# Model trunk: feed-forward, recurrent and differential attention layers with cached keys

A Trainium2 kernel in Tile, and a series of changes to it. Each change is traced through the code, then its result is given.

The kernel carries 544 token columns (512 sequence tokens and 32 request tokens) through feed-forward, recurrent and attention layers. Each fp32 operand of `product` and `mm3` is split into a rounded high part and a low remainder, and the two accumulate partial products of those parts in PSUM. The feed-forward input product uses seven products on half-size blocks, whose summed operands lie in `xgh`, `xgl` and `F["e"]`. Rotated keys are spilled to the DRAM tiles `kscr`, and `load_head` reads them back per head into `kst` for the score matmuls in `s1`. Semaphores derived from tile accesses order engines and DMAs, and a tile waits at its first write until a slot of its tag is released.

## The inputs

The reference program's inputs, by name, type and shape:

~~~text
x_prompt: float32 [1, 512, 1024]
x_sample: float32 [8, 4, 1024]
p_prompt: float32 [2, 1, 512, 256]
p_sample: float32 [2, 8, 4, 256]
cache_k: float32 [20, 128, 16, 64]
cache_v: float32 [20, 128, 8, 128]
page_table: int32 [8, 2]
state_conv: float32 [1, 8, 3, 1024]
state_rglru: float32 [1, 8, 1024]
ffn1_norm: float32 [2, 1024]
ffn1_w_gu: float32 [2, 1024, 5632]
ffn1_w_down: float32 [2, 2816, 1024]
mix_norm: float32 [2, 1024]
rg_w_in: float32 [1, 1024, 2048]
rg_conv_w: float32 [1, 4, 1024]
rg_conv_b: float32 [1, 1024]
rg_w_a: float32 [1, 8, 128, 128]
rg_b_a: float32 [1, 1024]
rg_w_i: float32 [1, 8, 128, 128]
rg_b_i: float32 [1, 1024]
rg_lambda: float32 [1, 1024]
rg_w_out: float32 [1, 1024, 1024]
kv_norm: float32 [1024]
w_kv: float32 [1024, 2048]
attn_w_q: float32 [1, 1024, 1024]
lambda_q1: float32 [1, 64]
lambda_k1: float32 [1, 64]
lambda_q2: float32 [1, 64]
lambda_k2: float32 [1, 64]
attn_subln: float32 [1, 128]
attn_w_o: float32 [1, 1024, 1024]
ffn2_norm: float32 [2, 1024]
ffn2_w_gu: float32 [2, 1024, 5632]
ffn2_w_down: float32 [2, 2816, 1024]
ple_norm: float32 [2, 1024]
ple_w_gate: float32 [2, 1024, 1024]
ple_w_proj: float32 [2, 256, 1024]
final_norm: float32 [1024]
~~~

## The kernel

This version passes the check below. Parts that the changes do not touch are left out, as marked.

~~~python
import math
from contextlib import ExitStack
import concourse.bass as bass
import concourse.tile as tile
from concourse import mybir
from concourse._compat import with_exitstack
F32 = mybir.dt.float32
F32R = mybir.dt.float32r
I32 = mybir.dt.int32
AF = mybir.ActivationFunctionType
OP = mybir.AluOpType
AX = mybir.AxisListType
PSUM = bass.MemoryType.PSUM
DRAM = bass.MemoryType.DRAM
P = 128
D = 1024
KC = D // P
SEQ = 512
DB = 8
DS = 4
NS = DB * DS
T = SEQ + NS
TA = 256
TB = T - TA
TH = T // 2
P0 = 512 - TA
FF = 2816
FC = FF // P
PAGE = 128
NPG = 2
NH = 8
HD = 64
CW = 4
EPS = 1e-6
LAM0 = 0.8 - 0.6 * math.exp(-0.3)
NEG = -3.0e38
DOWN = ((0, 8), (8, 15), (15, 22))
UE = 3 + SEQ + DB * (CW - 1 + DS)
VEC = {}
# ... lines 40 to 50 left out
NVEC = _vec_layout()
CST = {}
# ... lines 53 to 58 left out
NCST = _cst_layout()
@with_exitstack
def trunk_kernel(ctx: ExitStack, tc: tile.TileContext, I, O):
    nc = tc.nc
    pe, dve, act, pool, sp = nc.tensor, nc.vector, nc.scalar, nc.gpsimd, nc.sync
    cp = ctx.enter_context(tc.tile_pool(name="cp", bufs=1))
    wp = ctx.enter_context(tc.tile_pool(name="wp", bufs=3))
    npool = ctx.enter_context(tc.tile_pool(name="np", bufs=2))
    dram = ctx.enter_context(tc.tile_pool(name="dr", bufs=1, space=DRAM))
    psbox = [None]
    def open_pool(name, **kw):
        cm = tc.tile_pool(name=name, reuse_waits="tile", **kw)
        return cm.__enter__(), lambda: cm.__exit__(None, None, None)
    vec = cp.tile([P, NVEC], F32, name="vec")
    x = cp.tile([P, KC, T], F32, name="x")
    class Halves:
        def __init__(self, name):
            self.name = name
            self.parts = [self.part(0), self.part(1)]
        def part(self, q, dtype=F32R):
            return cp.tile([P, KC // 2, T], dtype, tag=f"{self.name}{q}", name=self.name)
        def __getitem__(self, key):
            p, k, t = key
            return self.parts[k // 4][p, k % 4, t]
    xgh, xgl = Halves("xgh"), Halves("xgl")
    ones = cp.tile([P, P], F32, name="ones")
    onesr = cp.tile([P, P], F32R, name="onesr")
    ident = cp.tile([P, P], F32, name="ident")
    knew = cp.tile([P, KC, NS], F32, name="knew")
    spc = cp.tile([P, KC], F32, name="spc")
    spm = cp.tile([P, KC], F32, name="spm")
    lamv = cp.tile([P, 2], F32, name="lamv")
    crow = cp.tile([P, 1], F32, name="crow")
    gsub = cp.tile([P, 1], F32, name="gsub")
    smallc = cp.tile([P, 4], F32, name="smallc")
    smallt = cp.tile([P, 1], F32, name="smallt")
    idx = cp.tile([P, DB * NPG], I32, name="idx")
    SYNC = mybir.DependencyInfo(mybir.DependencyClass.Sync, mybir.DependencyReason.DATA)
    def v(name, k=0):
        at, _ = VEC[name]
        return vec[:, at + k : at + k + 1]
    def vs(name):
        at, n = VEC[name]
        return vec[:, at : at + n]
    def cst(name):
        at, n = CST[name]
        return I["cst"][:, at : at + n]
    kscr = [dram.tile([2, 2, 32, 4, SEQ], F32R, name=f"kscr{j}") for j in range(4)]
    qscr = [dram.tile([2, 2, P, SEQ], F32R, name=f"qscr{j}") for j in range(4)]
    vscr = dram.tile([2, 4, P, D], F32R, name="vscr")
    xscr = dram.tile([P, KC, T], F32, name="xscr")
    vnscr = dram.tile([NS, D], F32, name="vnscr")
    steps = []
    units, keeps, raw, ready = [], [], {}, {}
    def add_unit(unit, keep=None):
        units.append(unit)
        keeps.append(keep)
        return len(units) - 1
    def add(unit, fn, hold=0, keep=None):
        if unit is not None:
            add_unit(unit, keep)
        steps.append((unit, fn, hold, keep))
    waiting = []
    def later(fn, delay=1):
        waiting.append([delay, fn])
    def flush():
        for w in waiting[:]:
            w[0] -= 1
            if w[0] <= 0:
                waiting.remove(w)
                w[1]()
# ... lines 130 to 132 left out
    def load_unit():
# ... lines 134 to 139 left out
        t = wp.tile([P, 1024], F32, tag="raw", name="raw")
# ... lines 141 to 143 left out
    def split_unit():
        u = units[at["split"]]
        if isinstance(u, dict):
            ready[at["split"]] = u["split"]()
            at["split"] += 1
            return
        t, cols = raw.pop(at["split"])
        if keeps[at["split"]]:
            h, lo = keeps[at["split"]](cols)
        else:
            h = wp.tile([P, 1024], F32R, tag="wh", name="wh")
            lo = wp.tile([P, 1024], F32R, tag="wl", name="wl")
        done_by[at["split"]] = (split_adding if at["split"] in slow else split)(h[:, :cols], lo[:, :cols], t[:, :cols])
        ready[at["split"]] = h, lo
        at["split"] += 1
    def new_ps(name="ps"):
        return psbox[0].tile([P, 1024], F32, tag="ps", name=name)
    HALF = ((P0, 512, 0, TA), (512, 512 + TB, TA, T))
    def mm3(ps, wh, wl, ks, ah, al, first=True, last=True, halves=HALF):
        n = len(ks)
        for q, (wc, k) in enumerate(ks):
# ... lines 165 to 170 left out
    def body(ps):
        return ps[:, P0 : P0 + T]
    def split(hi, lo, src, eng=dve):
        first = act.copy(hi, src)
        eng.tensor_tensor(lo, src, hi.bitcast(F32), op=OP.subtract)
        return first
    def split_adding(hi, lo, src):
        first = act.copy(hi, src)
        act.activation(lo, hi.bitcast(F32), AF.Copy, scale=-1.0)
        pool.dma_start(lo.bitcast(F32), src, accum_op=OP.add)
        return first
    def split_gain(hi, lo, src, g):
        act.activation(hi, src, AF.Copy, scale=g)
        dve.scalar_tensor_tensor(lo, src, g, hi.bitcast(F32), op0=OP.mult, op1=OP.subtract)
    def cdma(out, in_, eng=sp):
        eng.dma_start(out.bitcast(F32), in_.bitcast(F32))
    def rsqrt_small(y, var):
        yi = y.bitcast(I32)
        n, nb = var.shape
        t = npool.tile([P, 17], F32, tag="rs_t", name="rs_t")[:n, :nb]
        h = npool.tile([P, 17], F32, tag="rs_h", name="rs_h")[:n, :nb]
# ... lines 192 to 200 left out
    def rsqrt_rows(out, ss, n, count, tr=None):
        nb = n // 32
        np_ = out.shape[0]
        if ss is not None:
            tr = npool.tile([P, T], F32, tag="tr", name="tr", bufs=1)[:, :n]
            for a, t0, t1 in ss if isinstance(ss, list) else [(ss, 0, n)]:
                dve.transpose(tr[:, t0:t1], a)
        var = npool.tile([P, 17], F32, tag="rs_v", name="rs_v")[:np_, :nb]
        y = npool.tile([P, 17], F32, tag="rs_y", name="rs_y")[:np_, :nb]
# ... lines 210 to 214 left out
    def square_in(m, eng=None):
        if m == 0:
            norm["acc"] = npool.tile([P, T], F32, tag="acc", name="acc", bufs=1)
            act.activation(norm["acc"], x[:, 0, :], AF.Square)
        else:
            sq = npool.tile([P, T], F32, tag="sq", name="sq", bufs=1)
# ... lines 221 to 223 left out
    def norm_split():
        if not norm["old"]:
            return
        hi = npool.tile([P, T], F32R, tag="sq", name="acch", bufs=1)
        lo = npool.tile([P, T], F32R, tag="tr", name="accl", bufs=1)
        split(hi, lo, norm["acc"])
        norm["parts"] = hi, lo
    def norm_sums(sums=None):
        if not norm["old"]:
            return
# ... lines 234 to 240 left out
    def norm_chain():
# ... lines 242 to 244 left out
        rb = npool.tile([P, T], F32, tag="rb", name="rb", bufs=1)
        norm["ins"] = rsqrt_rows(rb, [(out, t0, t1) for out, (_, _, t0, t1) in zip(norm["sums"], HALF)], T, D)
        norm["rb"] = rb
    def norm_done():
        norm_split()
        norm_sums()
        norm_chain()
    def squares_sum(k):
        for out, (_, _, t0, t1) in zip(norm["sums"], HALF):
            pe.matmul(out, ones, norm["squares"][:, k, t0:t1], start=k == 0, stop=k == KC - 1)
    def x_ready(m, gain, hi=None, lo=None):
        hi, lo = (xgh, xgl) if hi is None else (hi, lo)
        split_gain(hi[:, m, :], lo[:, m, :], x[:, m, :], v(gain, m))
        square_in(m)
    F = {}
    def operands_begin():
        F["op"], F["closeo"] = open_pool("ffno", bufs=1)
        F["e"] = [F["op"].tile([P, KC // 2, 3, TH], F32R, name=f"e{s}") for s in "hl"]
    def weights_begin():
        F["r"], F["closer"] = open_pool("ffnr", bufs=3)
    def temps_begin(**kw):
        F["w"], F["closew"] = open_pool("ffnw", bufs=2, **kw)
    def operand_main(m, gain):
        xm = x[:, m, :]
        if m < KC // 2:
            u = (F.get("w") or F["tmp"]).tile([P, T], F32, tag="t2", name="u", bufs=2 if F.get("w") else 1)
            act.copy(u[:, :TH], xm[:, :TH])
            dve.tensor_tensor(u[:, TH:], xm[:, :TH], xm[:, TH:], op=OP.subtract)
            xm = u
        split_gain(xgh[:, m, :], xgl[:, m, :], xm, v(gain, m))
    def operand_more(m, gain):
        k = m - KC // 2
        pp = F.get("w") or F["tmp"]
        bk = pp.tile([P, T], F32, tag="t1", name="bk")
        bm = pp.tile([P, T], F32, tag="t2", name="bm", bufs=2 if F.get("w") else 1)
        e = pp.tile([P, 3, TH], F32, tag="cc", name="e", bufs=2 if F.get("w") else 1)
        act.activation(bk, x[:, k, :], AF.Copy, scale=v(gain, k))
        act.activation(bm, x[:, m, :], AF.Copy, scale=v(gain, m))
        dve.tensor_tensor(e[:, 0], bm[:, TH:], bk[:, TH:], op=OP.subtract)
        dve.scalar_tensor_tensor(e[:, 1], e[:, 0], -1.0, bk[:, :TH], op0=OP.mult, op1=OP.subtract)
        dve.scalar_tensor_tensor(e[:, 2], e[:, 1], -1.0, bm[:, :TH], op0=OP.mult, op1=OP.subtract)
        split(F["e"][0][:, k], F["e"][1][:, k], e)
    def operand(m, gain, pp=None):
        F["tmp"] = pp
        operand_main(m, gain)
        if m >= KC // 2:
            operand_more(m, gain)
    def second(q, k):
        if q in (1, 5):
            return [t.parts[0][:, k, TH * (q == 5) : TH * (q == 5) + TH] for t in (xgh, xgl)]
        if q in (2, 3):
            return [t.parts[1][:, k, TH * (q == 3) : TH * (q == 3) + TH] for t in (xgh, xgl)]
        return [t[:, k, {7: 0, 6: 1, 4: 2}[q], :] for t in F["e"]]
    def product(ps, q, w, c0, ks=range(KC // 2), first=True):
        wh, wl = w
        for k in ks:
            bh, bl = second(q, k)
            for s, (a, b) in enumerate(((wh, bh), (wh, bl), (wl, bh))):
                pe.matmul(
                    ps, a[:, c0 + k * P : c0 + k * P + P], b,
                    start=first and k == 0 and s == 0, stop=k == KC // 2 - 1 and s == 2, skip_group_check=True,
                )
    def ffn(l, which, gain_out, spill_x=False, beside=None, starts=False):
        wgu, wdn = I[f"{which}_gu"], I[f"{which}_dn"]
        U = [{} for _ in range(FC)]
        H = {}
        def late_low(hi, lo, src, delay=2):
            act.copy(hi, src)
            later(lambda: dve.tensor_tensor(lo, src, hi.bitcast(F32), op=OP.subtract), delay)
        def pair(cols=1024):
            return [wp.tile([P, 1024], F32R, tag=n, name=n)[:, :cols] for n in ("wh", "wl")]
        def unit_x(f):
            src = wgu[l, f]
            u = U[f]
            def load():
                u["x"] = wp.tile([P, 1024], F32, tag="raw", name="raw")
                ins = sp.dma_start(u["x"], src[:, 2:4, :].rearrange("p k n -> p (k n)"))
                if starts and f == 1:
                    tc.add_manual_dep(ins.ins, U[0]["acc"].ins.name, SYNC, reason="the first unit's sums first")
            def take(t):
                u["x"] = t
            def cut():
                hi, lo = pair()
                late_low(hi, lo, u["x"])
                return hi, lo
            return {"load": load, "split": cut, "take": take, "src": src, "open": lambda: True}
        def unit_y(f):
            src = wgu[l, f]
            u = U[f]
            def load():
                r = u["r"] = F["r"].tile([P, 4, 512], F32, tag="r", name="r")
                sp.dma_start(r[:, 0:4:2, :], src[:, 1:3, :])
                u["acc"] = pool.dma_start(r[:, 0:4:2, :], src[:, 0:2, :], accum_op=OP.add)
            def cut():
                sum6(f)
                hi, lo = pair()
                late_low(hi, lo, u["r"][:, 0:2, :].rearrange("p k n -> p (k n)"))
                return hi, lo
            return {"load": load, "split": cut, "open": lambda: F.get("r") is not None}
        def unit_z(f):
            u = U[f]
            def cut():
                sum3(f)
                hi, lo = pair()
                late_low(hi, lo, u["r"][:, 2:4, :].rearrange("p k n -> p (k n)"))
                return hi, lo
            return {"load": lambda: None, "split": cut, "open": lambda: True}
        def sum6(f):
            u = U[f]
            if "s6" not in u:
                u["s6"] = dve.tensor_tensor(u["r"][:, 1, :], u["r"][:, 0, :], u["x"][:, :512], op=OP.add)
        def sum3(f):
            u = U[f]
            if "s3" not in u:
                u["s3"] = dve.tensor_tensor(u["r"][:, 3, :], u["r"][:, 1, :], u["x"][:, 512:], op=OP.add)
        def load4(f):
            U[f]["a"] = F["w"].tile([P, 512], F32, tag="a", name="a", bufs=1)
            act.dma_start(U[f]["a"], wgu[l, f][:, 0, :])
        def low4(f):
            u = U[f]
            u["w4"] = [F["w"].tile([P, 512], F32R, tag=n, name=n, bufs=1) for n in ("w4h", "w4l")]
            late_low(*u["w4"], u["a"], 1)
        def finish():
            ready.pop(at["done"])
            at["done"] += 1
        def begin(f):
            u = U[f]
            u["ps"] = new_ps()
            u["b"], u["a_"] = u["ps"][:, :TH], u["ps"][:, 512 : 512 + TH]
            u["cc"] = F["w"].tile([P, 3, TH], F32, tag="cc", name="cc")
        def s0(f):
# ... lines 376 to 379 left out
            product(u["b"], 1, ready[u["ix"]], 0)
            act.copy(u["cc"][:, 0], u["b"])
        def s1(f):
            u = U[f]
            if f + 1 < H["b"]:
                sum3(f + 1)
                load4(f + 1)
            product(u["b"], 7, ready[u["iz"]], 0, first=False)
            t1 = u["t1"] = F["w"].tile([P, T], F32, tag="t1", name="t1")
            dve.tensor_tensor(t1[:, TH:], u["b"], u["cc"][:, 2], op=OP.add)
            if f or starts:
                scaled(f)
            finish()
        def scaled(f):
            t1 = U[f]["t1"]
            dve.tensor_tensor(t1[:, TH:], t1[:, TH:], norm["rb"][:, TH:], op=OP.mult)
# ... lines 396 to 406 left out
        def s3(f):
            u = U[f]
            product(u["a_"], 2, ready[u["ix"]], 512)
            up_first(f)
            finish()
        def up_first(f):
            u = U[f]
            u["t2"] = F["w"].tile([P, T], F32, tag="t2", name="t2")
            dve.tensor_tensor(u["t2"][:, :TH], u["a_"], u["cc"][:, 0], op=OP.add)
# ... lines 416 to 434 left out
        def s6(f):
            u = U[f]
            product(u["c"], 3, ready[u["iz"]], 512, first=False)
            dve.tensor_tensor(u["t2"][:, TH:], u["c"], u["cc"][:, 1], op=OP.add)
            low4(f)
# ... lines 440 to 478 left out
        def down_part(m, part, ks, w, first, last):
            a, b = DOWN[part]
            mm3(H["ps", m], *w, [(k - a, k - a) for k in ks], H["hh"], H["hl"], first, last)
        def down_done(m, part):
            ps = H.pop(("ps", m))
            t = F["w"].tile([P, T], F32, tag="t1", name="dn")
# ... lines 485 to 496 left out
        def down(m, part):
            a, b = DOWN[part]
            def go(wh, wl):
                H["ps", m] = new_ps()
                w = wh, wl
                if m == 0:
                    H["w0"] = w
                    down_part(0, part, range(a, a + 4), w, True, False)
                    return
                if m == 1:
                    down_part(1, part, range(a, b - 1), w, True, False)
                    for q, y in ((0, H["w0"]), (1, w)):
                        down_part(q, part, [b - 1], y, False, True)
                        down_done(q, part)
                    return
                down_part(m, part, range(a, b), w, True, True)
                down_done(m, part)
                if beside and part == 0 and m == 4:
                    beside()
            return go
        def down_rest(part):
            a, b = DOWN[part]
            down_part(0, part, range(a + 4, b - 1), H["w0"], False, False)
        def group(a, b):
            H["a"], H["b"] = a, b
            H["order"] = tc.manual_schedule(engines={mybir.EngineType.PE, mybir.EngineType.DVE, mybir.EngineType.Activation})
            H["order"].__enter__()
            if a == 0:
                hp, H["close"] = F.pop("h", None) or open_pool("ffnh", bufs=1, side="right")
                H["hh"] = hp.tile([P, KC, T], F32R, name="hh")
                H["hl"] = hp.tile([P, KC, T], F32R, tag="hl", name="hl")
        def step(fn, *args, hold=-1):
            add(None, lambda: fn(*args), hold)
        for part, (a, b) in enumerate(DOWN):
            for f in range(a, b):
                u = U[f]
                u["ix"], u["iy"], u["iz"] = (add_unit(q(f)) for q in (unit_x, unit_y, unit_z))
                if f == a:
                    add(None, lambda a=a, b=b: group(a, b))
                if f == 0:
                    step(first_products)
# ... lines 538 to 551 left out
            step(s4, b - 1, hold=1)
            add(None, lambda: H.pop("order").__exit__(None, None, None))
            step(down_rest, part, hold=1)
            for m in range(1, KC):
                add(wdn[l, m][:, a:b, :], down(m, part), int(m == 1))
    def recurrent(gain_out):
        G = {}
        AI = ("ba", "bi")
        def begin():
# ... lines 561 to 563 left out
            G["h"] = rp.tile([P, KC, T], F32, name="hs", bufs=1)
            G["yh"] = yp.tile([P, KC, T], F32R, name="yh")
            G["yl"] = yp.tile([P, KC, T], F32R, name="yl")
            G["sc"] = rp.tile([P, KC, DB, CW - 1], F32, name="sc", bufs=1)
            G["h0"] = rp.tile([P, KC, DB], F32, name="h0", bufs=1)
            G["nc"] = rp.tile([P, KC, DB + 1, CW - 1], F32, name="ncv", bufs=1)
            G["nh"] = rp.tile([P, KC, DB + 1], F32, name="nh", bufs=1)
            G["w"] = rp.tile([P, KC, 2, P], F32, name="wai", bufs=1)
# ... lines 572 to 574 left out
        def tmp(tag, bufs=1, cols=T):
            return G["pool"].tile([P, cols], F32, tag=tag, name=tag, bufs=bufs)
        def steps_of(t):
            return t[:, SEQ:].rearrange("p (b s) -> p b s", s=DS)
        def u_step(m):
            def go(wh, wl):
# ... lines 581 to 595 left out
                W = UE - 3
# ... lines 597 to 609 left out
        def rg_step(m):
            def go():
                cv = G.pop(("cv", m))
                if m % 2 == 0:
                    G["t"] = G["pool"].tile([P, 2, T], F32, tag="t", name="t", bufs=2)
# ... lines 615 to 628 left out
                s = G["pool"].tile([P, 2, T], F32, tag="s", name="s", bufs=1)
# ... lines 630 to 715 left out
    B = {}
    def ple_begin(l, final):
        B["pool"], B["close"] = open_pool(f"ple{l}", bufs=2)
        pp = B["pool"]
        B["p"] = pp.tile([P, 2, T], F32, name="p", bufs=1)
        B["ph"] = pp.tile([P, 2, T], F32R, name="ph", bufs=1)
        B["pl"] = pp.tile([P, 2, T], F32R, name="pl", bufs=1)
        if not final:
            kp, B["closek"] = open_pool("kv", bufs=2, side="right")
            B["kv"] = kp
            B["kh"] = kp.tile([P, KC, T], F32R, name="kvh", bufs=1)
            B["kl"] = kp.tile([P, KC, T], F32R, name="kvl", bufs=1)
        sp.dma_start(B["p"], I["p"][l])
    def ple_final(l):
        kept = {}
        def part(q):
            if q is None:
                return slice(P0, P0 + T), slice(0, T), T, HALF
            p0, p1, t0, t1 = HALF[q]
            return slice(p0, p1), slice(t0, t1), t1 - t0, (HALF[q],)
        def keep(key):
            def alloc(cols):
                kept[key] = [B["pool"].tile([P, cols], F32R, name=f"k{s}{key[0]}{key[1]}", bufs=1) for s in "hl"]
                return kept[key]
            return alloc
        def gate(m, q):
            pr, tr, n, halves = part(q)
            def go(wh=None, wl=None):
# ... lines 744 to 749 left out
                if m == 0:
                    norm_done()
                    B["rb"] = norm["rb"]
                    B["acc"] = B["pool"].tile([P, T], F32, name="facc", bufs=1)
                    for k in range(2):
                        split(B["ph"][:, k, :], B["pl"][:, k, :], B["p"][:, k, :])
                z = B["z"] = B["pool"].tile([P, T], F32, tag="z", name="z")[:, :n]
# ... lines 757 to 759 left out
        def proj(m, q):
            pr, tr, n, halves = part(q)
            def go(wh=None, wl=None):
# ... lines 763 to 773 left out
                else:
                    sq = B["pool"].tile([P, T], F32, tag="fsq", name="fsq")[:, :n]
# ... lines 776 to 782 left out
        def store(q):
            pr, tr, n, _ = part(q)
            def go():
# ... lines 786 to 788 left out
                rb = B["pool"].tile([P, T], F32, tag="frb", name="frb")[:, :n]
# ... lines 790 to 797 left out
        FULL = 2
# ... lines 799 to 807 left out
    def ple(l):
# ... lines 809 to 819 left out
        def gate(m):
            def go(wh, wl):
# ... lines 822 to 829 left out
                z = B["z"] = B["pool"].tile([P, T], F32, tag="z", name="z")
# ... lines 831 to 836 left out
    def rope_tables(pp, scale):
        cr = pp.tile([P, T], F32, name="cr", bufs=1)
        sr = pp.tile([P, T], F32, name="sr", bufs=1)
        sp.dma_start(cr, I["cos"])
        sp.dma_start(sr, I["sin"])
        for r in (cr, sr):
            if scale == 1.0:
                dve.tensor_tensor(r, r, norm["rb"], op=OP.mult)
            else:
                dve.scalar_tensor_tensor(r, r, scale, norm["rb"], op0=OP.mult, op1=OP.mult)
        return cr, sr
    def rope(pp, psa, psb, cr, sr):
        o1 = pp.tile([P, T], F32, tag="o1", name="o1")
        o2 = pp.tile([P, T], F32, tag="o2", name="o2")
        t = pp.tile([P, T], F32, tag="ot", name="ot", bufs=1)
        dve.tensor_tensor(o1, body(psa), cr, op=OP.mult)
        dve.tensor_tensor(t, body(psb), sr, op=OP.mult)
        dve.tensor_tensor(o1, o1, t, op=OP.subtract)
        dve.tensor_tensor(o2, body(psa), sr, op=OP.mult)
        dve.tensor_tensor(t, body(psb), cr, op=OP.mult)
        dve.tensor_tensor(o2, o2, t, op=OP.add)
        return o1, o2
    def spill(pp, scr, o, e):
        h = pp.tile([P, SEQ], F32R, tag="sph", name="sph", bufs=2)
        lo = pp.tile([P, SEQ], F32R, tag="spl", name="spl", bufs=1)
        split(h, lo, o[:, :SEQ])
        for s, t in ((0, h), (1, lo)):
            for hc in range(4):
                cdma(scr[s, e, :, hc, :], t[hc * 32 : (hc + 1) * 32, :])
    def shared_kv():
        def kstep(c):
            j, e = divmod(c, 2)
            def go(wh, wl):
                if c == 0:
                    B["pool"], B["close"] = open_pool("rope", bufs=2)
                    B["cr"], B["sr"] = rope_tables(B["pool"], 1.0)
                pp = B["pool"]
                ps = new_ps()
                mm3(ps, wh, wl, [(k, k) for k in range(KC)], B["kh"], B["kl"])
                if e == 0:
                    B["psa"] = ps
                    return
                os = rope(pp, B["psa"], ps, B["cr"], B["sr"])
                for s, o in enumerate(os):
                    pool.tensor_copy(knew[:, 2 * j + s, :], o[:, SEQ:])
                    sp.dma_start(O["k"][2 * j + s], o)
                    spill(pp, kscr[j], o, s)
                if c == KC - 1:
                    B["close"]()
                    B["closek"]()
                    temps_begin(side="right")
            return go
        TC = ((0, P), (P, 2 * P), (2 * P, 3 * P), (3 * P, 4 * P), (T - P, T))
        def vstep(nh, kk):
            def go(wh, wl):
# ... lines 892 to 900 left out
                for q in range(2):
                    k = 2 * kk + q
                    wv = slice(q * 512, (q + 1) * 512)
                    for c, (t0, t1) in enumerate(TC):
                        for s, (a, w) in enumerate(((B["kh"], wh), (B["kh"], wl), (B["kl"], wh))):
                            pe.matmul(banks[c], a[:, k, t0:t1], w[:, wv], start=k == 0 and s == 0, stop=k == KC - 1 and s == 2)
                operand(4 * nh + kk, "ffn11", pp)
                if nh == 0 and kk == 0:
# ... lines 909 to 911 left out
                if nh == 0 and kk == 2:
                    rt = B["rt"] = pp.tile([P, 5], F32, name="rt", bufs=1)
# ... lines 914 to 920 left out
                for c in range(5):
                    vo = pp.tile([P, 512], F32, tag="vo", name="vo")
                    dve.tensor_scalar(vo, banks[c], B["rt"][:, c : c + 1], None, op0=OP.mult)
                    if c < 4:
                        vh = pp.tile([P, 512], F32R, tag="vh", name="vh")
                        vl = pp.tile([P, 512], F32R, tag="vl", name="vl")
# ... lines 927 to 941 left out
    def attention(gain_out):
        A = {"paced": {}, "work": []}
# ... lines 944 to 953 left out
        def vn(j):
            return flat[32 * j : 32 * j + 32, 4096:4352]
        def small(shape, tag, bufs=2):
            return A["x"].tile(shape, F32, tag=tag, name=tag, bufs=bufs)
        def gather(n, t=None):
            which, b = n // DB, ORDER[n % DB]
            for g in range(NPG):
# ... lines 961 to 964 left out
                if t in A["paced"]:
                    tc.add_manual_dep(ins.ins, A["paced"][t].ins.name, SYNC, reason="pace of the gathers")
        ORDER = (0, 2, 4, 6, 1, 3, 5, 7)
        def load_head(h):
            j, h2 = divmod(h, 2)
            k = A["x"].tile([P, 2, 2, SEQ], F32R, tag="kst", name="kst", bufs=2)
            src = kscr[j].rearrange("s e d c t -> (e d) s c t")[:, :, 2 * h2 : 2 * h2 + 2, :]
            for r in (k[:64], k[64:]):
                cdma(r, src)
            A["k", h] = k
        def load_values(h):
            vt = A["v", h] = A["x"].tile([P, 2, 4, P], F32R, tag="vt", name="vt", bufs=1)
            for s in range(2):
                cdma(vt[:, s], vscr[s].rearrange("c p v -> p c v")[:, :, h * P : (h + 1) * P])
        def begin():
            xp, A["closex"] = open_pool("attx", bufs=1)
            A["x"] = xp
            A["z"] = xp.tile([P, KC, 4, 48], F32, name="z")
            A["nmask"] = xp.tile([P, NS], F32, name="nmask")
            A["hm"] = xp.tile([P, 4], F32, name="hm")
            A["page"] = xp.tile([P, 2048], F32, name="page")
            A["a"], A["closea"] = open_pool("atta", bufs=2)
            ap_ = A["a"]
            tr = A["tri"] = ap_.tile([P, 2, 512], F32, tag="pr", name="trif")[:, 0, :384]
            A["mask"] = ap_.tile([P, 384], F32R, name="mask", bufs=1)
            A["idr"] = ap_.tile([P, P], F32R, name="idr", bufs=1)
            A["sel"] = ap_.tile([P, P], F32, name="sel", bufs=1)
            sp.dma_start(tr, cst("tri"))
            for n in ("nmask", "hm", "sel"):
                sp.dma_start(A[n], cst(n))
            A["dth"] = ap_.tile([P, 1664], F32R, name="dth", bufs=1)
            A["dtl"] = ap_.tile([P, 1664], F32R, name="dtl", bufs=1)
# ... lines 997 to 1013 left out
        def qstep(c):
            j, e = divmod(c, 2)
            def go(wh, wl):
# ... lines 1017 to 1021 left out
                elif c == 3:
                    ps = A["ps"].tile([P, 2, 512], F32, tag="s", name="s", bufs=2).rearrange("p a b -> p (a b)")
                else:
                    ps = A["g"].tile([P, 1024], F32, tag="g", name="g")
# ... lines 1026 to 1033 left out
                if e == 0:
                    A["or"] = [qp.tile([P, T], F32R, tag=n, name=n, bufs=2) for n in ("o1", "o2")]
                    os = A["os"] = [o.bitcast(F32) for o in A["or"]]
                    def first():
                        for o, r in zip(os, (cr, sr)):
                            dve.tensor_tensor(o, pb, r, op=OP.mult)
                    work.append(first)
                else:
                    os, ors = A["os"], A["or"]
                    ts = [qp.tile([P, T], F32, tag="ot", name="ot", bufs=2) for _ in range(2)]
                    qs = A["q", j] = A["x"].tile([P, 4, SEQ], F32R, tag="qst", name="qst", bufs=3)
                    def second():
                        for t, r in zip(ts, (sr, cr)):
                            dve.tensor_tensor(t, pb, r, op=OP.mult)
                    def third(s):
                        o, op = os[s], (OP.subtract, OP.add)[s]
                        dve.tensor_tensor(o, o, ts[s], op=op)
                        h = qp.tile([P, SEQ], F32R, tag="sph", name="sph", bufs=2)
# ... lines 1052 to 1070 left out
        def run_work(n):
            for fn in A["work"][:n]:
                fn()
            del A["work"][:n]
        def requests_begin():
# ... lines 1076 to 1080 left out
            A["dtz"] = cp_.tile([P, 4, NPG, DB, 32], F32, name="dtz")
            A["dtn"] = cp_.tile([P, 4, P], F32, name="dtn")
            A["od"] += [cp_.tile([P, SEQ], F32, name=f"od{n}") for n in range(3)]
# ... lines 1084 to 1086 left out
            zc = cp_.tile([P, KC, P], F32, tag="zs", name="zc")
# ... lines 1088 to 1092 left out
            new = A["ps"].tile([P, 512], F32, tag="o", name="new")
# ... lines 1094 to 1100 left out
            A["sn"] = cp_.tile([P, 4, NS], F32, name="sn")
            flat_sn = A["sn"].rearrange("p j t -> p (j t)")
            act.copy(flat_sn, new[:, :P])
            sn = A["ps"].tile([P, 512], F32, tag="o", name="sn")
# ... lines 1105 to 1108 left out
            A["S"] = A["g"].tile([P, 4, 256], F32, tag="w", name="S")
        def scores(par):
            S = A["S"]
# ... lines 1112 to 1120 left out
        def soft():
            S, sn, cp_ = A["S"], A["sn"], A["c"]
            m1, m2, s1, s2 = (cp_.tile([P, 4], F32, name=f"sm{q}") for q in range(4))
# ... lines 1124 to 1126 left out
            pr = A["spr"] = cp_.tile([P, 4, 256], F32, tag="zs", name="spr")
# ... lines 1128 to 1141 left out
        def combine():
            pt = A["g"].tile([P, 4 * NPG, P], F32, tag="w", name="cmb")
            nt = A["ps"].tile([P, 512], F32, tag="o", name="cmn")
# ... lines 1145 to 1148 left out
            t = A["c"].tile([P, 1024], F32, tag="zs", name="dt")[:, :512]
# ... lines 1150 to 1168 left out
        def values(par):
            if par == 0:
                A["out"] = A["g"].tile([P, 4, 256], F32, tag="w", name="outp")
# ... lines 1172 to 1181 left out
            if par == 1:
# ... lines 1183 to 1192 left out
                t = A["c"].tile([P, 1024], F32, tag="zs", name="sods")
# ... lines 1194 to 1198 left out
        def requests_out():
            ps = A["ps"].tile([P, 512], F32, tag="o", name="sdt")
            for j in range(4):
                pe.transpose(ps[:, j * P : j * P + P], A["sod"][:, j, :], ident)
            d, sq = A["sd"]
            src = ps.rearrange("p (j i) -> p j i", i=32)[:, :, :16]
            act.activation(sq.rearrange("p (j i) -> p j i", i=16), src, AF.Square)
            act.copy(d.rearrange("p (j i) -> p j i", i=16), src)
        def requests_norm():
            d, sq = A["sd"]
            ss = A["ps"].tile([P, 512], F32, tag="o", name="sss")
            pe.matmul(ss[:, :256], ones, sq, start=True, stop=True)
            tr = A["c"].tile([P, 256], F32, name="str")
            dve.transpose(tr, ss[:, :256])
# ... lines 1213 to 1219 left out
        def s1(h, i):
            j, h2 = divmod(h, 2)
            n = (i + 1) * P
            nn = max(n, 256)
            S = A["ps"].tile([P, 2, 512], F32, tag="s", name="s", bufs=2)
            k = A["k", h]
            for c in range(2):
                q = A["q", j][:, 2 * h2 + c, i * P : (i + 1) * P]
                pe.matmul(S[:, c, :nn], q, k[:, 0, c, :nn], start=True, stop=False)
                pe.matmul(S[:, c, :nn], q, k[:, 1, c, :nn], start=False, stop=False)
                m0 = P if i == 0 else 0
                A["paced"][4 * h + i] = pe.matmul(S[:, c, nn - 256 : nn], A["idr"], A["mask"][:, m0 : m0 + 256], start=False, stop=True)
            nm, sm = small([P, 2], "nm", 3), small([P, 2], "sm", 3)
            pr = A["a"].tile([P, 2, 512], F32, tag="pr", name="pr")
            def rest():
                dve.tensor_reduce(nm, S[:, :, :n], AX.X, OP.max, negate=True)
                for c in range(2):
                    act.activation(pr[:, c, :n], S[:, c, :n], AF.Exp, bias=nm[:, c : c + 1], accum_out=sm[:, c : c + 1])
            A["pr", h, i] = pr, sm
            return rest
        BY_POOL = {(h, i) for h in () for i in (2, 3)}
        def s2(h, i):
# ... lines 1242 to 1244 left out
            dve.tensor_tensor(sm, sm, lamv, op=OP.mult)
            act.activation(pr[:, 1, :n], pr[:, 1, :n], AF.Copy, scale=sm[:, 1:2])
            d = A["a"].tile([P, 512], F32, tag="dd", name="dd")
            if (h, i) in BY_POOL:
                act.activation(pr[:, 0, :n], pr[:, 0, :n], AF.Copy, scale=sm[:, 0:1])
                pool.tensor_tensor(d[:, :n], pr[:, 0, :n], pr[:, 1, :n], op=OP.add)
            else:
                dve.scalar_tensor_tensor(d[:, :n], pr[:, 0, :n], sm[:, 0:1], pr[:, 1, :n], op0=OP.mult, op1=OP.add)
            A["d", h, i] = d
        def s3(h, i):
            n = (i + 1) * P
            d = A.pop(("d", h, i))
            dt = A["ps"].tile([P, 512], F32, tag="dt", name="dt")
            for kb in range(i + 1):
                pe.transpose(dt[:, kb * P : (kb + 1) * P], d[:, kb * P : (kb + 1) * P], ident)
            def blocks(t):
                return bass.AP(tensor=t.tensor, offset=t[:, i * P : i * P + 1].offset, ap=[t.ap[0], [384, i + 1], [1, P]])
# ... lines 1262 to 1264 left out
        def s4(h):
            vt = A.pop(("v", h))
            A.pop(("k", h))
            o = A["ps"].tile([P, 512], F32, tag="o", name="o")
# ... lines 1269 to 1275 left out
            sq = npool.tile([P, T], F32, tag="sq", name="osq", bufs=1)[:, :SEQ]
# ... lines 1277 to 1279 left out
        GROUPS = ((0, 1, 2, 3), (4, 5, 6), (7,))
        GROUP = {h: (g, q) for g, hs in enumerate(GROUPS) for q, h in enumerate(hs)}
        def head_sum(h):
            ss = A["ps"].tile([P, 512], F32, tag="o", name="ss")
# ... lines 1284 to 1286 left out
            if q == 0:
                A["tr"] = npool.tile([P, T], F32, tag="tr", name="tr", bufs=1)[:, :SEQ] if g < 2 else A["a"].tile([P, 512], F32, tag="dd", name="trl")
            dve.transpose(A["tr"][r, :], ss[r, :])
        def heads_norm(g):
            n = 32 * len(GROUPS[g])
            r4 = A["r4", g] = A["od"][(4, 3)[g]] if g < 2 else A["a"].tile([P, 2, 512], F32, tag="pr", name="r4l")[:, 0, :]
            rsqrt_rows(r4[:n], None, SEQ, P, A["tr"][:n])
        def head_out(h):
            q = GROUP[h][1]
            r = slice(32 * q, 32 * q + 32)
            bc = A["ps"].tile([P, 512], F32, tag=("o", "dt", "dt")[GROUP[h][0]], name="bc")
# ... lines 1298 to 1303 left out
        def at_t(t, fn, *a):
            plan.setdefault(t, []).append((fn, a))
# ... lines 1306 to 1331 left out
        EARLY, LATE = 3, 5
        WO = {(29, 32, 33)[m]: m for m in range(EARLY)}
# ... lines 1334 to 1359 left out
        def early(m):
            def go(wh, wl):
                if m == 0:
                    ps = A["g"].tile([P, 1024], F32, tag="w", name="w")
                else:
                    ps = A["ps"].tile([P, 2, 512], F32, tag="s", name="s", bufs=2).rearrange("p a b -> p (a b)")
# ... lines 1366 to 1368 left out
        def early_more():
            for m in range(EARLY):
                mm3(*A["w", m], [(k, k) for k in range(4, 7)], xgh, xgl, first=False, last=False)
        base = len(units) + KC
        slow.update(range(base + 0, base + 6))
        def late_weights(cols):
            t = A["x"].tile([P, 2, 2, SEQ], F32R, tag="kst", name="kst", bufs=2).rearrange("p s c t -> p (s c t)")
            return t[:, :cols], t[:, cols : 2 * cols]
# ... lines 1377 to 1389 left out
        def o_done(m, ps):
            dve.tensor_tensor(x[:, m, :], body(ps), x[:, m, :], op=OP.add)
            square_in(m, dve)
            if m >= KC // 2:
                operand_more(m, gain_out)
# ... lines 1395 to 1410 left out
            def go(wh, wl):
                ps = new_ps()
                mm3(ps, wh, wl, [(k, k) for k in range(KC)], xgh, xgl)
                o_done(m, ps)
# ... lines 1415 to 1431 left out
    def start():
# ... lines 1433 to 1438 left out
        first = [wp.tile([P, 1024], dt, tag=n, name=n) for n, dt in (("raw", F32), ("wh", F32R), ("wl", F32R))]
        half = [slice(0, 512), slice(512, 1024)]
        wx = units[0]["src"]
        def load_half(hf):
            sp.dma_start(first[0][:, half[hf]], wx[:, 2 + hf])
        def split_half(hf):
            raw0, h, lo = (t[:, half[hf]] for t in first)
            split(h, lo, raw0)
        for k in range(KC):
            sp.dma_start(x[:, k, :], I["x"][:, k, :])
            if k in (0, 4):
                load_half(k // 4)
# ... lines 1451 to 1459 left out
        for _ in range(12):
            pe.matmul(warm[:, :P], ones, ones, start=True, stop=True)
        norm["sums"] = [warm[:, p0:p1] for p0, p1, _, _ in HALF]
        F["h"] = open_pool("ffnh", bufs=1, side="right")
        norm["squares"] = F["h"][0].tile([P, KC, T], F32, tag="hl", name="squares")
        for k in range(KC):
# ... lines 1466 to 1468 left out
            act.activation(norm["squares"][:, k, :], x[:, k, :], AF.Square)
        norm["old"] = True
        for k in range(KC // 2, KC):
            operand_more(k, "ffn10")
            if k == 4:
                split_unit()
        pool.dma_start(ident, cst("ident"))
        pool.dma_start(smallc, I["cst"][:, CST["c0"][0] : CST["c0"][0] + 4])
    def tables():
        tp, tclose = open_pool("tab", bufs=1)
        pt = tp.tile([P, DB * NPG], I32, name="pt", bufs=1)
        io = tp.tile([P, DB * NPG], I32, name="io", bufs=1)
        pool.dma_start(pt, I["page_table"].to_broadcast([P, DB * NPG]))
        pool.iota(io, pattern=[[0, DB * NPG]], base=0, channel_multiplier=1)
        dve.tensor_scalar(pt, pt, PAGE, None, op0=OP.mult)
        dve.tensor_tensor(idx, pt, io, op=OP.add)
        lv = tp.tile([P, 4, HD], F32, name="lv", bufs=1)
        pool.dma_start(lv, I["lams"].to_broadcast([P, 4 * HD]).rearrange("p (a d) -> p a d", a=4))
        n = KC + 2
        e = tp.tile([P, n], F32, name="e_in", bufs=1)
        z = tp.tile([P, KC], F32, name="e_z", bufs=1)
        s = tp.tile([P, HD], F32, name="e_s", bufs=1)
        dve.tensor_scalar(z, vs("lam"), -1.0, None, op0=OP.mult)
        dve.tensor_tensor(e[:, :KC], z, vs("lam"), op=OP.min)
        for q in range(2):
            dve.scalar_tensor_tensor(
                s, lv[:, 2 * q, :], 1.0, lv[:, 2 * q + 1, :], op0=OP.mult, op1=OP.mult, accum_out=e[:, KC + q : KC + q + 1],
            )
        dve.tensor_scalar(e, e, -87.0, 88.0, op0=OP.max, op1=OP.min)
        fl = tp.tile([P, n], F32, name="e_f", bufs=1)
        g = tp.tile([P, n], F32, name="e_g", bufs=1)
        it = tp.tile([P, n], I32, name="e_i", bufs=1)
        magic = 12582912.0
        dve.tensor_scalar(fl, e, 1.0 / math.log(2.0), magic, op0=OP.mult, op1=OP.add)
        dve.tensor_scalar(fl, fl, magic, None, op0=OP.subtract)
        dve.scalar_tensor_tensor(e, fl, -0.693359375, e, op0=OP.mult, op1=OP.add)
        dve.scalar_tensor_tensor(e, fl, 2.12194440e-4, e, op0=OP.mult, op1=OP.add)
        dve.tensor_scalar(g, e, 1.0 / 40320, 1.0 / 5040, op0=OP.mult, op1=OP.add)
        for q in (720, 120, 24, 6, 2, 1, 1):
            dve.tensor_tensor(g, g, e, op=OP.mult)
            dve.tensor_scalar(g, g, 1.0 / q, None, op0=OP.add)
        dve.tensor_scalar(it, fl, 127.0, 8388608.0, op0=OP.add, op1=OP.mult)
        dve.tensor_tensor(g, g, it.bitcast(F32), op=OP.mult)
        ex = g[:, :KC]
        w = tp.tile([P, KC], F32, name="e_w", bufs=1)
        w2 = tp.tile([P, KC], F32, name="e_w2", bufs=1)
        a = tp.tile([P, KC], F32, name="e_a", bufs=1)
        dve.tensor_scalar(w, ex, 2.0, None, op0=OP.add)
        dve.reciprocal(w, w)
        dve.tensor_tensor(w, w, ex, op=OP.mult)
        dve.tensor_tensor(w2, w, w, op=OP.mult)
        dve.tensor_scalar(a, w2, 1.0 / 17, 1.0 / 15, op0=OP.mult, op1=OP.add)
        for q in (13, 11, 9, 7, 5, 3, 1):
            dve.tensor_tensor(a, a, w2, op=OP.mult)
            dve.tensor_scalar(a, a, 1.0 / q, None, op0=OP.add)
        dve.scalar_tensor_tensor(a, a, 2.0, w, op0=OP.mult, op1=OP.mult)
        dve.tensor_scalar(z, z, 0.0, None, op0=OP.max)
        dve.tensor_tensor(a, a, z, op=OP.add)
        dve.tensor_scalar(spc, a, 4.0, None, op0=OP.mult)
        dve.tensor_scalar(spm, a, -8.0, None, op0=OP.mult)
        dve.memset(lamv[:, 0:1], 1.0)
        l1 = lamv[:, 1:2]
        dve.tensor_tensor(l1, g[:, KC + 1 : KC + 2], g[:, KC : KC + 1], op=OP.subtract)
        dve.tensor_scalar(l1, l1, LAM0, None, op0=OP.subtract)
        dve.scalar_tensor_tensor(crow, l1, smallc[:, 1:2], smallc[:, 0:1], op0=OP.mult, op1=OP.add)
        dve.tensor_scalar(gsub, v("subln"), 1.0 - LAM0, None, op0=OP.mult)
        tclose()
    def begin_tables():
        with tc.issue_after(norm["ins"].ins):
            tables()
# ... lines 1539 to 1576 left out
def kernel(**inputs):
# ... lines 1578 to 1583 left out
    def tok(a, b, n):
        t = np.concatenate([a.reshape(SEQ, n), b.reshape(NS, n)], 0)
        return np.ascontiguousarray(t.T.reshape(n // P, P, T).transpose(1, 0, 2))
# ... lines 1587 to 1592 left out
    def quarters(w):
        r = w.reshape(2, 2, KC // 2, P, 2, FC, P).transpose(0, 5, 3, 4, 1, 2, 6)
        return np.ascontiguousarray(np.stack([r[:, :, :, 0, 1], r[:, :, :, 0, 0], r[:, :, :, 1, 0], r[:, :, :, 1, 1]], 3)).reshape(2, FC, P, 4, 512)
    def chan(a):
        return a.reshape(-1, P).T
    perm = np.arange(D).reshape(4, 4, 2, 32).transpose(0, 2, 1, 3).reshape(-1)
    A = {}
# ... lines 1600 to 1629 left out
    pos = np.concatenate([np.arange(SEQ), np.tile(NPG * PAGE + np.arange(DS), DB)]).astype(np.float32)
    ang = (np.tile(inv, 4)[:, None] * pos[None, :]).astype(np.float64)
# ... lines 1632 to 1634 left out
    def put(name, a):
        at, n = CST[name]
        cst[: a.shape[0], at : at + n] = a
# ... lines 1638 to 1656 left out
    ins = {n: nc.dram_tensor(f"in_{n}", a.shape, _mybir.dt.from_np(a.dtype), kind="ExternalInput").ap() for n, a in A.items()}
    res = {n: nc.dram_tensor(f"out_{n}", s, F32, kind="ExternalOutput").ap() for n, s in outs.items()}
# ... lines 1659 to 1676 left out
~~~

## The check

Each version is built for the chip and then run in the instruction-level simulator with its race detector on. The run must end, and the outputs must be finite and agree with the reference within bounds. A version can fail by a data race (a PSUM bank conflict among them), a semaphore race, a deadlock, NaN or inf, wrong values, a read of memory that it has not written, or a refusal by the build. The simulator fills memory that was never written with NaN and refuses most reads of bytes that still belong to an earlier tile. Tile gives a tile its slot at its first write; tiles of one tag take their slots in the order in which the code first writes them, while other ready work may be reordered; a deadlock over slots is found when the kernel is built.

## Change 1, to the kernel above

~~~diff
--- before.py
+++ after.py
@@ -1225,8 +1225,8 @@
             k = A["k", h]
             for c in range(2):
                 q = A["q", j][:, 2 * h2 + c, i * P : (i + 1) * P]
-                pe.matmul(S[:, c, :nn], q, k[:, 0, c, :nn], start=True, stop=False)
-                pe.matmul(S[:, c, :nn], q, k[:, 1, c, :nn], start=False, stop=False)
+                pe.matmul(S[:, c, :nn], q, k[:, c, 0, :nn], start=True, stop=False)
+                pe.matmul(S[:, c, :nn], q, k[:, c, 1, :nn], start=False, stop=False)
                 m0 = P if i == 0 else 0
                 A["paced"][4 * h + i] = pe.matmul(S[:, c, nn - 256 : nn], A["idr"], A["mask"][:, m0 : m0 + 256], start=False, stop=True)
             nm, sm = small([P, 2], "nm", 3), small([P, 2], "sm", 3)
~~~

In `s1` the two matmuls of the keys into `S` now index `k` with `c` on its second axis and the constant 0 or 1 on its third. Two things are to be checked: whether the axis order that `load_head` gives the `kst` tile is the one that `s1` reads, and whether each score in `S[:, c]` sums the high and low parts of the same key component that `q` holds.

`load_head` reads `kscr[j]` through `"s e d c t -> (e d) s c t"` and cuts the `c` axis to `2 * h2 : 2 * h2 + 2`. The tile `k` of shape `[P, 2, 2, SEQ]` is therefore indexed row, `s`, `c`, `t`. `spill` stores `h` at `s` = 0 and `lo` at `s` = 1. The changed `s1` reads `k[:, c, 0, :nn]` and `k[:, c, 1, :nn]`, so its `c` selects high or low and its constant selects the component. Both axes have length 2, so every shape fits, every index is in bounds and all bytes are written; nothing refuses the build or the read.

`q` is component `2 * h2 + c`. For `c` = 0 the two matmuls add the high parts of key components 0 and 1, so `S[:, 0]` is q0·(K0 high + K1 high). For `c` = 1 they add the two low parts, which are only the remainders `src - hi`, so `S[:, 1]` carries almost nothing besides the mask.

Neither score is q·(high + low) of one component. `rest` exponentiates both and `s2` combines them, so the sequence tokens' attention output is wrong.

Verdict: it gives wrong values.

Result: the version gave wrong values.

~~~text
output 0 (1, 512, 1024): relative error 5.606e-01 (under 2e-2 is asked for); farthest at (0, 436, 928): 396.2047119140625 for -105.1215591430664
output 1 (8, 4, 1024): relative error 5.669e-06 (under 2e-2 is asked for); farthest at (4, 2, 676): 96.76707458496094 for 96.75262451171875
output 2 (1, 512, 16, 64): relative error 4.567e-06 (under 2e-2 is asked for); farthest at (0, 328, 1, 22): 2.074178695678711 for 2.0751705169677734
output 3 (1, 512, 8, 128): relative error 4.538e-06 (under 2e-2 is asked for); farthest at (0, 411, 3, 122): 22.067487716674805 for 22.06652069091797
output 4 (8, 4, 16, 64): relative error 3.542e-06 (under 2e-2 is asked for); farthest at (5, 3, 13, 59): -46.037559509277344 for -46.03805160522461
[cut]
~~~

## Change 2, to the kernel above

~~~diff
--- before.py
+++ after.py
@@ -103,7 +103,7 @@
     def cst(name):
         at, n = CST[name]
         return I["cst"][:, at : at + n]
-    kscr = [dram.tile([2, 2, 32, 4, SEQ], F32R, name=f"kscr{j}") for j in range(4)]
+    kscr = [dram.tile([2, P, 2, SEQ], F32R, name=f"kscr{j}") for j in range(4)]
     qscr = [dram.tile([2, 2, P, SEQ], F32R, name=f"qscr{j}") for j in range(4)]
     vscr = dram.tile([2, 4, P, D], F32R, name="vscr")
     xscr = dram.tile([P, KC, T], F32, name="xscr")
@@ -856,13 +856,12 @@
         dve.tensor_tensor(t, body(psb), cr, op=OP.mult)
         dve.tensor_tensor(o2, o2, t, op=OP.add)
         return o1, o2
-    def spill(pp, scr, o, e):
+    def spill(pp, scr, o, e, eng):
         h = pp.tile([P, SEQ], F32R, tag="sph", name="sph", bufs=2)
-        lo = pp.tile([P, SEQ], F32R, tag="spl", name="spl", bufs=1)
+        lo = pp.tile([P, SEQ], F32R, tag="spl", name="spl", bufs=2)
         split(h, lo, o[:, :SEQ])
         for s, t in ((0, h), (1, lo)):
-            for hc in range(4):
-                cdma(scr[s, e, :, hc, :], t[hc * 32 : (hc + 1) * 32, :])
+            cdma(scr[e, :, s, :], t, eng)
     def shared_kv():
         def kstep(c):
             j, e = divmod(c, 2)
@@ -879,8 +878,9 @@
                 os = rope(pp, B["psa"], ps, B["cr"], B["sr"])
                 for s, o in enumerate(os):
                     pool.tensor_copy(knew[:, 2 * j + s, :], o[:, SEQ:])
-                    sp.dma_start(O["k"][2 * j + s], o)
-                    spill(pp, kscr[j], o, s)
+                    eng = pool if j == 3 else sp
+                    eng.dma_start(O["k"][2 * j + s], o)
+                    spill(pp, kscr[j], o, s, eng)
                 if c == KC - 1:
                     B["close"]()
                     B["closek"]()
@@ -968,9 +968,10 @@
         def load_head(h):
             j, h2 = divmod(h, 2)
             k = A["x"].tile([P, 2, 2, SEQ], F32R, tag="kst", name="kst", bufs=2)
-            src = kscr[j].rearrange("s e d c t -> (e d) s c t")[:, :, 2 * h2 : 2 * h2 + 2, :]
-            for r in (k[:64], k[64:]):
-                cdma(r, src)
+            for r in (0, 64):
+                for e in range(2):
+                    src = kscr[j][e].rearrange("(c d) s t -> d c s t", d=32)[:, 2 * h2 : 2 * h2 + 2]
+                    cdma(k[r + 32 * e : r + 32 * e + 32], src)
             A["k", h] = k
         def load_values(h):
             vt = A["v", h] = A["x"].tile([P, 2, 4, P], F32R, tag="vt", name="vt", bufs=1)
@@ -1225,8 +1226,8 @@
             k = A["k", h]
             for c in range(2):
                 q = A["q", j][:, 2 * h2 + c, i * P : (i + 1) * P]
-                pe.matmul(S[:, c, :nn], q, k[:, 0, c, :nn], start=True, stop=False)
-                pe.matmul(S[:, c, :nn], q, k[:, 1, c, :nn], start=False, stop=False)
+                pe.matmul(S[:, c, :nn], q, k[:, c, 0, :nn], start=True, stop=False)
+                pe.matmul(S[:, c, :nn], q, k[:, c, 1, :nn], start=False, stop=False)
                 m0 = P if i == 0 else 0
                 A["paced"][4 * h + i] = pe.matmul(S[:, c, nn - 256 : nn], A["idr"], A["mask"][:, m0 : m0 + 256], start=False, stop=True)
             nm, sm = small([P, 2], "nm", 3), small([P, 2], "sm", 3)
~~~

The key scratch `kscr` gets a new layout, which `spill`, `load_head` and `s1` follow; `spl` gets two buffers, and the stores for `j == 3` move to the `pool` queue. Two things are to be checked: whether the rows and axes of `kst` hold what `s1` multiplies with `q`, and whether every read of `kscr[j]` waits for the writes from whichever queue issued them.

`spill` now writes `scr[e, :, s, :]` from a whole `[P, SEQ]` tile, whose row is 32·c + d. Two values of `e` times two of `s` make four stores of 128 × 512, which cover `[2, P, 2, SEQ]` exactly. `load_head` views `kscr[j][e]` as `d c s t` and fills rows `r + 32 * e` to `r + 32 * e + 32` for `r` of 0 and 64. Row e·32 + d of each 64-row half thus holds `[c, s, t]`. `s1` reads `k[:, c, 0]` and `k[:, c, 1]`: the high and low parts of component `2 * h2 + c`, the one `q` holds. The blocking steps lie on the DRAM side, and each SBUF destination is 32 plain partitions.

For `j == 3` the stores go out on `pool` and the loads on `sp`. The Trainium skill's page "DMA: Bandwidth & Descriptors" says that only a completion semaphore orders a DMA behind another's write. `kscr[j]` is a pool tile, so its four writes are recorded as accesses, and each load waits for the semaphores of the writes whose bytes it reads, on either queue. The second `spl` slot is rewritten only after its store has read it.

Verdict: it passes the check.

Result: the version passed the check.

## Change 3, to the kernel above

~~~diff
--- before.py
+++ after.py
@@ -276,13 +276,12 @@
         k = m - KC // 2
         pp = F.get("w") or F["tmp"]
         bk = pp.tile([P, T], F32, tag="t1", name="bk")
-        bm = pp.tile([P, T], F32, tag="t2", name="bm", bufs=2 if F.get("w") else 1)
-        e = pp.tile([P, 3, TH], F32, tag="cc", name="e", bufs=2 if F.get("w") else 1)
+        e = F["sums"][:, k] if "sums" in F else pp.tile([P, 3, TH], F32, tag="cc", name="e", bufs=2 if F.get("w") else 1)
         act.activation(bk, x[:, k, :], AF.Copy, scale=v(gain, k))
-        act.activation(bm, x[:, m, :], AF.Copy, scale=v(gain, m))
-        dve.tensor_tensor(e[:, 0], bm[:, TH:], bk[:, TH:], op=OP.subtract)
+        g = v(gain, m)
+        dve.scalar_tensor_tensor(e[:, 0], x[:, m, TH:], g, bk[:, TH:], op0=OP.mult, op1=OP.subtract)
         dve.scalar_tensor_tensor(e[:, 1], e[:, 0], -1.0, bk[:, :TH], op0=OP.mult, op1=OP.subtract)
-        dve.scalar_tensor_tensor(e[:, 2], e[:, 1], -1.0, bm[:, :TH], op0=OP.mult, op1=OP.subtract)
+        dve.scalar_tensor_tensor(e[:, 2], x[:, m, :TH], g, e[:, 1], op0=OP.mult, op1=OP.add)
         split(F["e"][0][:, k], F["e"][1][:, k], e)
     def operand(m, gain, pp=None):
         F["tmp"] = pp
@@ -308,7 +307,11 @@
         wgu, wdn = I[f"{which}_gu"], I[f"{which}_dn"]
         U = [{} for _ in range(FC)]
         H = {}
-        def late_low(hi, lo, src, delay=2):
+        def late_low(hi, lo, src, delay=2, minus=False):
+            if minus:
+                act.activation(hi, src, AF.Copy, scale=-1.0)
+                later(lambda: dve.scalar_tensor_tensor(lo, src, -1.0, hi.bitcast(F32), op0=OP.mult, op1=OP.subtract), delay)
+                return
             act.copy(hi, src)
             later(lambda: dve.tensor_tensor(lo, src, hi.bitcast(F32), op=OP.subtract), delay)
         def pair(cols=1024):
@@ -363,7 +366,7 @@
         def low4(f):
             u = U[f]
             u["w4"] = [F["w"].tile([P, 512], F32R, tag=n, name=n, bufs=1) for n in ("w4h", "w4l")]
-            late_low(*u["w4"], u["a"], 1)
+            late_low(*u["w4"], u["a"], 1, True)
         def finish():
             ready.pop(at["done"])
             at["done"] += 1
@@ -523,7 +526,7 @@
             H["order"].__enter__()
             if a == 0:
                 hp, H["close"] = F.pop("h", None) or open_pool("ffnh", bufs=1, side="right")
-                H["hh"] = hp.tile([P, KC, T], F32R, name="hh")
+                H["hh"] = hp.tile([P, KC, T], F32R, tag="hh", name="hh")
                 H["hl"] = hp.tile([P, KC, T], F32R, tag="hl", name="hl")
         def step(fn, *args, hold=-1):
             add(None, lambda: fn(*args), hold)
~~~

`operand_more` drops `bm`, reads `x` directly and forms `e[:, 2]` with the opposite sign, while `low4` negates the weights it splits into `w4`; `hh` gets an explicit tag. Two things are to be checked: whether every product that reads `e[:, 2]` takes its weights from `w4`, and whether the slots of tag `t2` still rotate without a stall now that `bm` is gone.

`e[:, 2]` was -`e[:, 1]` - `bm`; it is now `x[:, m, :TH]` times `g` plus `e[:, 1]`, the same sum negated, up to rounding, and `split` passes that sign to both parts. `second` returns index 2 of `F["e"]` for `q` = 4 only. The printed products 1 and 2 take the halves of `ix`, and 7 and 3 those of `iz`; `iy` holds two sums. In the printed lines quarter 0 of `wgu` reaches SBUF unsummed only through `load4`, and `low4` cuts it into `w4`. That leaves products 4, 5 and 6 for `w4` and the two sums of `iy`. Product 3 pairs the sum of all four quarters with one plain block of `x`; product 4 is its mirror, since `e[:, 2]` combines all four blocks of `x`, so it takes one plain quarter, which is `w4`. With `minus`, `hi` is the rounded -`src` and `lo` is -`src` - `hi`, so the pair sums to -`src`. Two negations leave product 4 unchanged.

In `F["w"]` the tag `t2` has two slots. `operand_main` writes and reads each `u` before it returns, so each `u` is released by instructions that precede the next `t2` tile. `bm` was read only inside `operand_more`, which now takes no `t2` slot and reads `x`, a resident tile of `cp`. No printed line sets `F["sums"]`, so `e` stays a `cc` tile, and `hh` is the only user of its tag.

Verdict: it passes the check.

Result: the version passed the check.

## Change 4, on top of change 3

~~~diff
--- before.py
+++ after.py
@@ -1465,6 +1465,9 @@
         norm["sums"] = [warm[:, p0:p1] for p0, p1, _, _ in HALF]
         F["h"] = open_pool("ffnh", bufs=1, side="right")
         norm["squares"] = F["h"][0].tile([P, KC, T], F32, tag="hl", name="squares")
+        F["sums"] = F["h"][0].tile([P, KC, T], F32, tag="hh", name="sums").rearrange("p k t -> p (k t)")[
+            :, : 6 * T
+        ].rearrange("p (k a t) -> p k a t", k=KC // 2, a=3)
         for k in range(KC):
             if k in (0, 4):
                 split_half(k // 4)
@@ -1475,6 +1478,7 @@
             operand_more(k, "ffn10")
             if k == 4:
                 split_unit()
+        del F["sums"]
         pool.dma_start(ident, cst("ident"))
         pool.dma_start(smallc, I["cst"][:, CST["c0"][0] : CST["c0"][0] + 4])
     def tables():
~~~

At the start, `operand_more` writes its three sums into a view of a new tile `sums` of tag `hh` in pool `ffnh`, instead of tiles of tag `cc`. Two things are to be checked: whether all uses of `sums` end before `H["hh"]` is first written in their shared slot, and whether the rearranged view gives each `k` its own region of the shape `split` expects.

`start` calls `operand_more(k, "ffn10")` for `k` from 4 to 7, which writes `F["sums"][:, 0]` to `F["sums"][:, 3]`. Each region is written by three `scalar_tensor_tensor` instructions and read by the copy and the subtract inside `split`; nothing else touches it. `del F["sums"]` follows that loop, so each later `operand_more` finds no such key and takes a `cc` tile. `group` with `a == 0` pops the same pool and makes `H["hh"]` under tag `hh`, which has one slot. That tile's first write waits for the accessors of `sums`, all of them issued in `start` and none needing `H["hh"]`. The wait therefore ends, and no circle over the slot can form. The second feed-forward opens a fresh `ffnh`.

The tile has `KC` × `T` = 8 × 544 = 4352 floats, and the view keeps 6 × 544 = 3264 of them. Split with `k` = 4 and `a` = 3, that leaves 3264 / 12 = 272 = `TH`. Each `k` owns 816 adjacent floats, disjoint from the others, shaped `[P, 3, TH]` like `F["e"][0][:, k]`. `sums` and `H["hh"]` have equal shapes of 4-byte elements, so the slot does not grow.

Verdict: it passes the check.

Result: the version passed the check.

## Change 5, on top of change 2

~~~diff
--- before.py
+++ after.py
@@ -1226,8 +1226,8 @@
             k = A["k", h]
             for c in range(2):
                 q = A["q", j][:, 2 * h2 + c, i * P : (i + 1) * P]
-                pe.matmul(S[:, c, :nn], q, k[:, c, 0, :nn], start=True, stop=False)
-                pe.matmul(S[:, c, :nn], q, k[:, c, 1, :nn], start=False, stop=False)
+                pe.matmul(S[:, c, :nn], q, k[:, 0, c, :nn], start=True, stop=False)
+                pe.matmul(S[:, c, :nn], q, k[:, 1, c, :nn], start=False, stop=False)
                 m0 = P if i == 0 else 0
                 A["paced"][4 * h + i] = pe.matmul(S[:, c, nn - 256 : nn], A["idr"], A["mask"][:, m0 : m0 + 256], start=False, stop=True)
             nm, sm = small([P, 2], "nm", 3), small([P, 2], "sm", 3)
~~~

In `s1` the two matmuls of the keys into `S` index `k` with the constant 0 or 1 on its second axis and `c` on its third, while `kscr`, `spill` and `load_head` stay as they are. Two things are to be checked: whether `load_head` fills `kst` in the axis order that `s1` reads, and whether both matmuls for one `c` take the high and low parts of the component in `q`.

In the version it starts from, `kscr[j]` is `[2, P, 2, SEQ]` with axes `e`, row, `s`, `t`. `load_head` views `kscr[j][e]` as `"(c d) s t -> d c s t"` and copies two values of `c` into 32 rows of `k`. The tile is thus indexed row, `c`, `s`, `t`, with `h` at `s` = 0 and `lo` at `s` = 1, as `spill` stores them. The changed `s1` reads `k[:, 0, c, :nn]` and `k[:, 1, c, :nn]`, so its constant walks over the components and its `c` picks the part. Each of the two axes has length 2, hence every access is legal, in bounds and to written bytes.

For `c` = 0, `q` is component `2 * h2`, and its matmuls take the high part of that component and then the high part of component `2 * h2 + 1`. For `c` = 1, `q` is component `2 * h2 + 1`, and the matmuls take the low remainders of both components.

`S[:, 0]` therefore mixes two keys and `S[:, 1]` is close to the mask alone. The softmax in `rest` and the combination in `s2` use these scores, so the sequence tokens come out with wrong values.

Verdict: it gives wrong values.

Result: the version gave wrong values.

~~~text
output 0 (1, 512, 1024): relative error 5.606e-01 (under 2e-2 is asked for); farthest at (0, 436, 928): 396.2047119140625 for -105.12055969238281
output 1 (8, 4, 1024): relative error 5.557e-06 (under 2e-2 is asked for); farthest at (4, 2, 676): 96.76707458496094 for 96.75274658203125
output 2 (1, 512, 16, 64): relative error 3.554e-06 (under 2e-2 is asked for); farthest at (0, 166, 15, 41): -34.21574401855469 for -34.216651916503906
output 3 (1, 512, 8, 128): relative error 3.538e-06 (under 2e-2 is asked for); farthest at (0, 166, 2, 39): 1.4819917678833008 for 1.4810428619384766
output 4 (8, 4, 16, 64): relative error 3.513e-06 (under 2e-2 is asked for); farthest at (5, 3, 13, 59): -46.037559509277344 for -46.038055419921875
[cut]
~~~
